# A change to a kernel

A Trainium2 kernel in raw Bass. Each change is traced through the code before it is run; then its result is given, and at the end why.

## The inputs

From the reference program:

~~~python
D_MODEL = 1024
BATCH = 1
SEQ = 256
DEPTH = 2
LRU_WIDTH = D_MODEL // 2
LRU_HEADS = 8
LRU_HEAD_DIM = LRU_WIDTH // LRU_HEADS
CONV_WIDTH = 4
LRU_C = 8.0
RWKV_WIDTH = D_MODEL // 2
RWKV_HEAD_DIM = 64
RWKV_HEADS = RWKV_WIDTH // RWKV_HEAD_DIM
DECAY_LORA = 64
AAA_LORA = 64
GATE_LORA = 128
RWKV_IN = 3 * RWKV_WIDTH + DECAY_LORA + AAA_LORA + GATE_LORA
EVEN_IN = 2 * LRU_WIDTH + RWKV_IN
GN_EPS = 64e-5
DIFF_HEAD_DIM = 64
DIFF_HEADS = D_MODEL // (2 * DIFF_HEAD_DIM)
DIFF_V_DIM = 2 * DIFF_HEAD_DIM
QKV_DIM = 2 * DIFF_HEADS * 2 * DIFF_HEAD_DIM + DIFF_HEADS * DIFF_V_DIM
ROPE_DIM = DIFF_HEAD_DIM // 4
ROPE_THETA = 500000.0
Q_BLOCK = 128
FFN_DIM = 2816
N_EXPERTS = 8
TOP_K = 2
EXPERT_DIM = 3584
RMS_EPS = 1e-6
F32 = jnp.float32
HEAD_DIM = 64
H_MLA = 8
H_MOBA = 8
MLA_WIDTH = H_MLA * HEAD_DIM
MOBA_WIDTH = H_MOBA * HEAD_DIM
D_MIX = MLA_WIDTH + MOBA_WIDTH
Q_LORA = 256
KV_LORA = 128
NOPE_DIM = 64
ROPE_DIM_2 = 32
V_DIM = HEAD_DIM
QK_DIM = NOPE_DIM + ROPE_DIM_2
def setup_inputs(seed=0):
    out = dict(first_inputs(seed))
    for name, value in second_inputs(seed + 1).items():
        if name != "x":
            out[name + "_2"] = value
    return out
def setup_inputs(seed=0):
    import zlib
    import numpy as np
    out = dict(_drawn_inputs(seed))
    spreads = {}
    factors = {'e_gate_a_b': 8.0,
     'e_gate_x_b': 8.0,
     'e_k_k': 5.003,
     'e_k_a': 2.867,
     'e_gn_w': 3.784,
     'e_gn_b': 3.861,
     'o_k_norm': 3.204,
     'o_lambda_q1': 2.719,
     'o_subln': 4.035,
     'norm_g_2': 8.0,
     'b_ada_2': 8.0,
     'mla_q_norm_g_2': 8.0,
     'mla_w_uq_2': 2.847,
     'mla_kv_norm_g_2': 8.0,
     'mla_q_g_2': 8.0,
     'mla_k_g_2': 8.0,
     'moba_q_g_2': 8.0,
     'moba_k_g_2': 8.0,
     'rel_bias_2': 4.944}
    for name, (base, spread) in spreads.items():
        noise = np.random.default_rng([zlib.crc32(name.encode()), seed]).standard_normal(out[name].shape)
        drawn = base * np.exp(spread * noise) if base else spread * noise
        out[name] = __import__('jax').numpy.asarray(drawn.astype(out[name].dtype))
    for name, factor in factors.items():
        out[name] = (out[name] * factor).astype(out[name].dtype)
    return out
~~~

## The kernel

This version passes the check below. Parts that the changes do not touch are left out, as marked.

~~~python
import math
from contextlib import ExitStack
import numpy as np
import concourse.bass as bass
from concourse import mybir
F32 = mybir.dt.float32
F32R = mybir.dt.float32r
I32 = mybir.dt.int32
U32 = mybir.dt.uint32
ALU = mybir.AluOpType
ACT = mybir.ActivationFunctionType
AX = mybir.AxisListType.X
P = 128
T = 256
TT = T // P
D = 1024
KD = D // P
# ... lines 18 to 37 left out
HEAD_PAIR = (2048, 0)
BASE_PAIRS = [(4096, 6144), (8192, 10240)]
FIRST_PAIRS = [(IN_BIG + 9728, IN_BIG + 11776), (IN_BIG + 13824, IN_BIG + 15872)]
FFN_PAIRS = [(IN_BIG, IN_BIG + 2048), (IN_BIG + 4096, IN_BIG + 6144)]
QKV_PAIRS = [(IN_BIG + 16384, IN_BIG + 18432), (IN_BIG + 20480, IN_BIG + 22528)]
# ... lines 43 to 107 left out
        self.bank = []
        self.index = {}
    def add(self, name, who, bank=None):
# ... lines 111 to 114 left out
        earlier = [j for j in range(i) if self.bank[j] == self.bank[i]]
# ... lines 116 to 121 left out
FFN_CHUNKS = [(0, FFN % BANK)] + [(FFN % BANK + c * BANK, BANK) for c in range(FFN // BANK)]
LEVELS = (2, 4, 8, 16, 32)
ADA_W = 2048
# ... lines 125 to 130 left out
    add = plan.add
# ... lines 132 to 194 left out
    last = len(FFN_CHUNKS) - 1
# ... lines 196 to 325 left out
        self.before = []
# ... lines 327 to 352 left out
def make_halves(I):
    halves = Halves()
    base, qkv, head = BASE_PAIRS, QKV_PAIRS, HEAD_PAIR
# ... lines 356 to 376 left out
    for c in QKV_ORDER:
        halves.over_k(("qkv", c), I["o_w_qkv"][0], c * BANK, BANK, ("qkv", c, TT - 1))
    for j in range(2):
        for c in range(2):
            src = I["o_w_o"][0][j * W:(j + 1) * W, c * BANK:(c + 1) * BANK].rearrange("(k p) n -> p k n", p=P)
            halves.add(("w_o", c, j), [KD // 2, BANK], src, ("w_o", c, TT - 1) if j else None)
    z0, z1 = Z_PAIRS
    b0, b1 = base
    for l in range(DEPTH2):
# ... lines 386 to 397 left out
        for j in (1, 0):
            for c in range(2):
                src = I["w_out_2"][l][j * W:(j + 1) * W, c * BANK:(c + 1) * BANK].rearrange("(k p) n -> p k n", p=P)
                halves.add(("wo2", l, c, j), [KD // 2, BANK], src, None if j else ("w_out", l, c, TT - 1))
# ... lines 402 to 431 left out
class Chain:
    def __init__(self, eng, own):
        self.eng, self.own, self.made = eng, own, {}
    def __call__(self, instruction, to=None):
        sem = self.own if to is None else to
# ... lines 437 to 446 left out
def build(nc, I, consts, buckets, out):
# ... lines 448 to 450 left out
    with ctx:
# ... lines 452 to 465 left out
        XT = sb("XT", [P, KD, T])
        YT = sb("YT", [P, KD, T])
        BIAS = sb("BIAS", [P, NE, T])
        big_base = nc.sbuf_base
        assert xn_base % 8192 == 0 and xt_base % 8192 == 0 and big_base % 8192 == 0
# ... lines 471 to 473 left out
        ROUTER = sb("ROUTER", [P, KD, NE])
# ... lines 475 to 478 left out
        bank = ctx.enter_context(nc.psum_tensor("bank", [P, 8 * BANK], F32))
        banks = [bank[:, i * BANK:(i + 1) * BANK] for i in range(8)]
        def R(at, n):
            assert at + n <= 25930
            return BIG[:, 12288 + at:12288 + at + n]
        def cst(name):
            at, n = WHERE[name]
            return CST[:, at:at + n]
# ... lines 487 to 490 left out
        def small(n):
            small_at[0] += n
            assert small_at[0] <= 768
            return SM[:, small_at[0] - n:small_at[0]]
        IDENT = cst("ident")
        filled = sem("bank_filled")
# ... lines 497 to 505 left out
        ada_used = sem("ada_slot_used")
# ... lines 507 to 599 left out
        def fill(pe, name):
            i = PLAN.index[name]
            before = PLAN.emptied_before(i)
            if before is not None:
                pe.wait_ge(emptied[before[0]], before[1])
            return banks[PLAN.bank[i]]
# ... lines 606 to 681 left out
        ADAW = [R(10240 + ADA_W * i, ADA_W) for i in range(ADA_SLOTS)]
        ADAS = [R(16384, ADA_W), R(8192, ADA_W), R(14336, ADA_W)]
# ... lines 684 to 686 left out
        XGH = v3(split_part("expert_x_high", 12288 + 16384, 1024), KD)
        XGL = v3(split_part("expert_x_low", 12288 + 17408, 1024), KD)
# ... lines 689 to 699 left out
        XTH = v3(split_part("x_high", 0, 2048, xn_base), KD)
        XTL = v3(split_part("x_low", 0, 2048, xt_base), KD)
# ... lines 702 to 775 left out
        s_cc = small(KD)
        s_mod = small(48)
        s_gs = small(KD)
# ... lines 779 to 782 left out
        for c in range(EC + 1):
            for kind, c_ in (("G", c), ("Up", c), ("Dn", c - 1)):
# ... lines 785 to 788 left out
        assert N_SPLIT % E_SLOTS == 0
# ... lines 790 to 797 left out
        for c in range(EC + 1):
# ... lines 799 to 809 left out
            if c < EC:
                for h in range(halves_of(c)):
                    E_PLAN.add(("Up", c, h), "v")
# ... lines 813 to 819 left out
        def e_at(kind, c, j=None):
            return E_TILES.index((kind, c, last_of(c) if j is None else j))
# ... lines 822 to 862 left out
        def expert_loads(sp):
            wait_used(sp, halves.index["qkv", QKV_ORDER[5], 1])
# ... lines 865 to 887 left out
        def _(sp):
            sp.dma_start(X[:, :, :], I["x"][0].rearrange("(m p) d -> p m d", p=P)).then_inc(x_loaded, 16)
            sp.dma_start(CST[:, 0:P], consts[:, 0:P]).then_inc(ident_loaded, 16)
            for i, (name, dims, src, at) in enumerate(halves.rows):
                if name == ("G", 0, 0):
                    sp.wait_ge(yT_ready, 1)
                elif name == ("qkv", QKV_ORDER[2], 0):
                    sp.wait_ge(filled, PLAN.filled(("hT", len(FFN_CHUNKS) - 1, 1)))
                elif name == ("qkv", QKV_ORDER[2], 1):
# ... lines 897 to 908 left out
                if halves.before[i] is not None:
# ... lines 910 to 918 left out
        def _(pool):
# ... lines 920 to 943 left out
            assert len(loads) == N_SMALL
# ... lines 945 to 961 left out
            def modulation_weights(first, end):
                for q in range(first, end):
                    i, k = divmod(q, KD)
                    if q >= ADA_SLOTS:
                        pool.wait_ge(ada_used, q - ADA_SLOTS + 1)
                    for h in range(2):
                        l, n0 = divmod(i * ADA_W + h * 1024, 3 * D)
# ... lines 969 to 971 left out
            pool.wait_ge(filled, PLAN.filled(("Up", 0, 1)))
            modulation_weights(0, ADA * KD)
# ... lines 974 to 985 left out
        def _(pe):
            mm = nc.tensor.matmul
# ... lines 988 to 996 left out
            def x_scaled(n, tag):
                pe.wait_ge(rms_diag, n)
                for u in range(4):
                    b = fill(pe, (tag, "xT", u))
                    for k in range(2):
                        for m in range(TT):
                            d = 2 * u + k
                            last = mm(b[:, (2 * k + m) * P:(2 * k + m + 1) * P],
                                      X[:, m, d * P:(d + 1) * P], DIAG[:, m, :], start=True, stop=True)
                    last.then_inc(filled, 1)
            def product(name, lhs, w, n, kt):
                b = fill(pe, name)
# ... lines 1009 to 1021 stand in the diff
                        ready(j)
                    high, low = split_half(pe, tile + (j,))
                    for m in range(TT):
                        if (j, m) == (0, 1) and between is not None:
                            between()
                        t = slice(m * P, (m + 1) * P)
                        for k in range(4):
# ... lines 1029 to 1035 stand in the diff
                for u in range(units):
                    b = fill(pe, name + (u,))
                    for rows, at, a in src(u):
                        last = nc.tensor.transpose(b[0:rows, at:at + P], a, IDENT)
                    last.then_inc(filled, 1)
            def mod_gate(l):
                for n in range(2):
                    b = fill(pe, ("mod_gate", l, n))
                    for j in range(4):
                        col = s_mod[:, 24 * l + 16 + 4 * n + j:24 * l + 17 + 4 * n + j]
                        last = mm(b[:, j * P:(j + 1) * P], col.broadcast_to([P, P]), IDENT, start=True, stop=True)
# ... lines 1047 to 1056 left out
            def w_in(c, j):
# ... lines 1058 to 1062 left out
                for u in units:
                    b = w_in_banks[u]
                    for i in range(2):
                        w = slice((2 * (u % 2) + i) * P, (2 * (u % 2) + i + 1) * P)
                        for k in range(4):
                            x = 4 * j + k
                            end = k == 3 and i == 1
                            signal = (filled if j else first_half_used if u == units[-1] else None) if end else None
                            three_passes(b[:, i * T:(i + 1) * T], high[:, k, w], XTH[:, x, :],
                                         low[:, k, w], XTL[:, x, :], x == 0 and i == 0, end and j == 1,
                                         signal, check=False)
            def lru_gates():
                pe.wait_ge(lru_w_loaded, 16 * 4)
                pe.wait_ge(conv_ready, 1)
                for u in range(4):
                    w = (GAW, GXW)[u // 2]
                    b = fill(pe, ("lru_gate", u))
                    for j in range(2):
                        c = 2 * (u % 2) + j
                        last = mm(b[:, j * T:(j + 1) * T], w[:, c, :], XC[:, c, :], start=True, stop=True)
                    last.then_inc(filled, 1)
            def loras():
                pe.wait_ge(small_loaded, 16 * N_SMALL)
                pe.wait_ge(lora_in, 2)
                for u in range(4):
# ... lines 1088 to 1090 left out
                    for j in range(2):
                        c = 2 * (u % 2) + j
                        last = mm(b[:, j * T:(j + 1) * T], WLA[rows, c * P:(c + 1) * P], src, start=True, stop=True)
                    last.then_inc(filled, 1)
            def gates_g():
                for u in range(2):
                    b = fill(pe, ("gate_g", u))
                    for j in range(2):
                        c = 2 * u + j
                        last = mm(b[:, j * T:(j + 1) * T], WG2[:, c * P:(c + 1) * P], SXG, start=True, stop=True)
                    last.then_inc(filled, 1)
            def key_sums():
# ... lines 1103 to 1105 left out
                for tt in range(TT):
                    for c in range(4):
                        at = 8 * tt + 2 * c
                        last = mm(b[:, at:at + 2], TMP[:, c, tt * P:(tt + 1) * P], cst("same_head")[:, 0:P:HALF],
                                  start=True, stop=True)
                last.then_inc(filled, 1)
            def key_norms():
                pe.wait_ge(key_roots, 1)
                for u in range(2):
                    b = fill(pe, ("key_norm", u))
                    for j in range(2):
                        for tt in range(TT):
                            at = (8 * tt + 2 * (2 * u + j)) * HALF
                            last = mm(b[:, j * T + tt * P:j * T + (tt + 1) * P], KX[:, at:at + P], IDENT,
                                      start=True, stop=True)
                    last.then_inc(filled, 1)
            def bonuses():
                pe.wait_ge(key_squares, 5)
                for u in range(2):
                    b = fill(pe, ("bonus", u))
                    for j in range(2):
                        last = mm(b[:, j * T:(j + 1) * T], cst("same_head"), TMP[:, 2 * u + j, :],
                                  start=True, stop=True)
                    last.then_inc(filled, 1)
            def rows_by_token(units):
                for u in units:
                    src = (KB, KT, PS[:, 8:12, :])[u // 2]
                    b = fill(pe, ("by_token", u))
# ... lines 1134 to 1155 left out
            def head_blocks(name, tt, lhs, rhs, n):
                b = [fill(pe, (name, tt, q)) for q in range(2)]
                for c in range(4):
                    for q in range(2):
                        for k in range(2):
                            r, t = slice(HALF * q, HALF * q + HALF), slice(tt * P + HALF * k, tt * P + HALF * k + HALF)
                            last = mm(b[q][HALF * k:HALF * k + HALF, c * n:(c + 1) * n], lhs(r, c, t), rhs(r, c, t),
# ... lines 1163 to 1174 left out
            for n, s in enumerate(LEVELS):
                for gr in range(4):
                    pe.wait_ge(inverse_in, 4 * n + gr + 1)
                    b = fill(pe, ("U", s, gr))
                    for i in range(4):
                        for r in chunks:
                            last = mm(b[r, i * HALF:(i + 1) * HALF], AM[r, 4 * gr + i, :], YI[r, 4 * gr + i, :],
                                      start=True, stop=True)
                    last.then_inc(filled, 1)
                for gr in range(4):
                    wait_taken(pe, ("U", s, gr))
                    for name in ("dY", "dX"):
# ... lines 1187 to 1189 left out
                        for i in range(4):
                            k = 4 * gr + i
                            lhs, rhs = (XI, UU) if name == "dY" else (UU, XI)
                            for r in chunks:
                                last = mm(b[r, i * HALF:(i + 1) * HALF], lhs[r, k, :], rhs[r, k, :],
# ... lines 1195 to 1197 left out
            mm(b[0:NE, 0:BIAS_ROW], s_relb[0:32, :], BUCK[0:32, :], start=True, stop=True).then_inc(filled, 1)
            def from_values(tt):
                for name, w in (("ZV", 0), ("OV", 1)):
                    b = fill(pe, (name, tt))
                    for h in range(8):
                        for r in chunks:
                            last = mm(b[r, h * 64:(h + 1) * 64], CB2[r, at_head(tt, h), w * HALF:(w + 1) * HALF],
# ... lines 1205 to 1208 left out
            for c in range(4):
# ... lines 1210 to 1212 left out
                def from_state(b, w, start, stop):
                    for p, q, ch, at in heads:
                        last = mm(b[q][r, p * HALF:(p + 1) * HALF], QR[ch, p, w, t0], ST[c % 2][ch, p, :],
# ... lines 1216 to 1228 left out
                for h, (p, q, ch, at) in enumerate(heads):
                    last = mm(b[r, at], YI[r, at_head(tt, h), :], z[r, at], start=h == 0, stop=h == 7,
# ... lines 1231 to 1235 left out
                if c < 3:
                    b = fill(pe, ("dS", c))
                    for p, q, ch, at in heads:
                        to = b[ch, p * HALF:(p + 1) * HALF]
                        mm(to, TMK[r, tt, at], SAN[r, at], start=True, stop=False, skip_group_check=True)
                        last = mm(to, TMT[r, tt, at], TMV[r, tt, at], start=False, stop=True, skip_group_check=True)
                    last.then_inc(filled, 1)
                for h, (p, q, ch, at) in enumerate(heads):
                    last = mm(out[q][r, p * HALF:(p + 1) * HALF], B1T[r, at_head(tt, h), :], SAN[r, at],
# ... lines 1245 to 1248 left out
            def w_out_half(c, j, between=None):
# ... lines 1250 to 1252 left out
                for m in range(TT):
                    if m and between is not None:
                        between()
                    t = slice(m * P, (m + 1) * P)
                    for k in range(4):
                        x = 4 * j + k
                        signal = (filled if j else first_half_used if m else None) if k == 3 else None
                        three_passes(w_out_banks[c][m], XTH[:, x, t], high[:, k, :], XTL[:, x, t], low[:, k, :],
                                     x == 0, x == KD - 1, signal)
# ... lines 1262 to 1276 left out
            w_out_half(0, 1)
            w_out_half(1, 1, first_columns_after_w_out)
            def second_columns(tag, row):
                wait_taken(pe, row)
                x_columns(tag, 1)
            def ffn_hidden(c):
                for m in range(TT):
                    b = fill(pe, ("hT", c, m))
                    wait_taken(pe, ("Up", c, m))
# ... lines 1286 to 1298 stand in the diff
                high, low = split_half(pe, ("Dn", c, n))
                for m in range(TT):
                    if m and between is not None:
# ... lines 1302 to 1308 stand in the diff
                         None if c else lambda: second_columns("ffn", ("w_out", 1, 1)))
# ... lines 1310 to 1323 stand in the diff
                x_columns("mix1", 0)
            ffn_down(last_c, 1, first_columns)
            for c in QKV_ORDER[:3]:
# ... lines 1327 to 1333 stand in the diff
                high, low = split_half(pe, name + (j,))
                t = slice(m * P, (m + 1) * P)
# ... lines 1336 to 1345 stand in the diff
                    b = fill(pe, ("qkT", u))
                    for j in range(2):
                        at = u % 4 // 2 * D + (4 * hf + u % 2 * 2 + j) * P
                        for m in range(TT):
                            last = nc.tensor.transpose(b[:, (2 * j + m) * P:(2 * j + m + 1) * P],
                                                       QKVB[:, m, at:at + P], IDENT)
                    last.then_inc(filled, 1)
                for u in (4 * hf + 2, 4 * hf + 3):
                    wait_taken(pe, ("qkT", u))
            def scores(u):
                qk = QKT[u // 4]
                b = [fill(pe, ("diff", "scores", u, c)) for c in range(2)]
                for m in range(TT):
                    w = (m + 1) * P
                    for c in range(2):
                        r = slice(64 * c, 64 * c + 64)
                        done = mm(b[c][:, m * P:m * P + w], qk[r, u % 4, m * P:(m + 1) * P], qk[r, 4 + u % 4, 0:w],
# ... lines 1363 to 1372 left out
            def values(u):
                wait_taken(pe, ("diff", "weightsT", u, 1))
                for m in range(TT):
                    b = fill(pe, ("diff", "values", u, m))
                    for c in range(2):
                        for k in range(m + 1):
                            last = mm(b[:, c * (P + 1):(c + 1) * (P + 1)], PT[:, u % 2, c, m + k, :], DIFF_V[k][:, u, :],
                                      start=k == 0, stop=k == m)
                    last.then_inc(filled, 1)
            def o_to_channels(units):
                pe.wait_ge(o_scaled, units[0] // 2 + 1)
                for u in units:
                    b = fill(pe, ("oT", u))
                    for j in range(2):
                        for m in range(TT):
# ... lines 1388 to 1395 stand in the diff
            scores(0)
            scores(1)
            for n in range(8, 12):
                qkv_unit(n)
            heads_to_channels(1)
            for u in range(UNITS + 1):
                if u < UNITS - 2:
                    scores(u + 2)
# ... lines 1404 to 1410 left out
            for c, j, m in W_O_UNITS:
                unit(("w_o", c), j, m)
            wait_taken(pe, ("mod", 2))
# ... lines 1414 to 1416 left out
            unit(("w_o", 0), 1, 0)
            unit(("w_o", 0), 1, 1)
            unit(("w_o", 1), 1, 0)
            wait_taken(pe, ("w_o", 0, 1))
            x_columns("moe", 0)
            unit(("w_o", 1), 1, 1)
# ... lines 1423 to 1427 left out
            def routed(m, ks):
                for k in ks:
                    last = mm(logits[:, m * NE:(m + 1) * NE], XT[:, k, m * P:(m + 1) * P], ROUTER[:, k, :],
                              start=(m, k) == (0, 0), stop=(m, k) == (TT - 1, KD - 1), skip_group_check=True)
# ... lines 1432 to 1439 left out
            routed(0, range(4, KD))
            routed(1, range(4, KD)).then_inc(filled, 1)
            b = fill(pe, "places")
            pe.wait_ge(choices, 1)
            for at, parts in ((0, (("before", 0),)), (NE, (("ones", 0), ("before", 1))),
                              (2 * NE, (("ones", 0), ("ones", 1)))):
                for i, (a, m) in enumerate(parts):
                    last = mm(b[:, at:at + NE], cst(a), s_mask[:, m, :], start=i == 0, stop=i == len(parts) - 1)
# ... lines 1448 to 1450 left out
            def gathered(it, b_of):
                for u in range(2):
                    b = b_of(u)
                    for k in range(4):
                        d = 4 * u + k
                        for m in range(TT):
                            last = mm(b[:, k * P:(k + 1) * P], XN[:, m, d * P:(d + 1) * P], PSEL[:, m, :],
                                      start=m == 0, stop=m == TT - 1)
                    last.then_inc(m_filled, 1)
            def scattered(it):
                for n in range(2):
                    for m in range(TT):
                        b = e_fill(pe, it, ("Y", m, n))
                        pe.wait_ge(ye_low, it * 2 + (n + 1))
                        mm(b, E_PT[:, m, :], YEH[:, n, :], start=True, stop=False)
                        mm(b, E_PT[:, m, :], YEL[:, n, :], start=False, stop=True).then_inc(m_filled, 1)
# ... lines 1467 to 1469 left out
            def item(it, first=False):
# ... lines 1471 to 1475 left out
                def expert_product(kind, c):
# ... lines 1477 to 1480 left out
                    for j in range(last_of(c) + 1):
                        high, low = e_split_tile((kind, c, j))
                        kk = 2048 // E_CHUNKS[c]
                        for h in range(hs):
                            for k in range(kk):
                                x = kk * j + k
                                signal = None
                                if k == kk - 1:
                                    signal = m_filled if j == last_of(c) else m_first if h == hs - 1 else None
                                n = slice(h * BANK, (h + 1) * BANK)
                                three_passes(b[h], XGH[:, x, :], high[:, k, n], XGL[:, x, :], low[:, k, n],
                                             x == 0, x == KD - 1, signal)
                def expert_down(c, tiles):
                    e_wait_taken(pe, it, ("hT", c, halves_of(c) - 1))
                    for j in tiles:
                        high, low = e_split_tile(("Dn", c, j))
                        for n in range(2):
                            for k in range(2):
                                x = 2 * j + k
                                cols = slice(n * BANK, (n + 1) * BANK)
                                three_passes(banks[E_BANKS + n][:, :],
# ... lines 1502 to 1505 left out
                def expert_hidden(c):
                    for h in range(halves_of(c)):
                        b = e_fill(pe, it, ("hT", c, h))
                        e_wait_taken(pe, it, ("Up", c, h))
# ... lines 1510 to 1512 left out
                for c in range(EC):
# ... lines 1514 to 1526 left out
                    expert_product("Up", c)
# ... lines 1528 to 1545 left out
            for l in range(DEPTH2):
                x_scaled(2 + l, ("h", l))
                def z_chunk(c, ready=None):
                    by_token(("z", l, c), ("z", l, c), HEAD0 if c == 0 else BANK, ready)
# ... lines 1550 to 1561 left out
                def scores(u):
                    g = u % 4
                    b = [fill(pe, ("pair", l, "scores", u, c)) for c in range(2)]
                    for m in range(TT):
                        q = slice(m * P, (m + 1) * P)
                        w = (m + 1) * P
                        for c in range(2):
# ... lines 1569 to 1573 left out
                            done = mm(b[c][:, m * P:m * P + w], queries, keys, start=True, stop=True)
# ... lines 1575 to 1584 left out
                def values(u):
# ... lines 1586 to 1588 left out
                    for m in range(TT):
                        for c in range(2):
                            h = 2 * g + c
                            at = (2 * m + c) * 65
                            for k in range(m + 1):
                                v_ = MOBA_V[k][:, h, :] if u < 4 else KV[:, k, h * P + 63:(h + 1) * P]
                                last = mm(b[:, at:at + 65], PT2[:, u % 2, c, m + k, :], v_, start=k == 0, stop=k == m)
# ... lines 1596 to 1606 left out
                def out_product(c, j):
                    high, low = split_half(pe, ("wo2", l, c, j))
                    for m in range(TT):
# ... lines 1610 to 1612 left out
                        for k in range(4):
                            x = 4 * j + k
                            signal = (first_half_used if m else None) if j else filled
                            three_passes(out_banks[c, m], XTH[:, x, t], high[:, k, :], XTL[:, x, t], low[:, k, :],
                                         x == 4, x == 3, signal if k == 3 else None)
# ... lines 1618 to 1663 left out
        def _(v):
# ... lines 1665 to 1693 left out
            def x_out(tag, gain=None, shift=None, units=range(4)):
                for u in units:
# ... lines 1696 to 1698 left out
                    if gain is None:
                        d2 = slice(2 * u, 2 * u + 2)
                        V(tt_(XTL[:, d2, :], b.rearrange("p (g t) -> p g t", g=2), XTH[:, d2, :].bitcast(F32), SUB), ev)
                        continue
                    for k in range(2):
# ... lines 1704 to 1706 left out
                        if shift is None:
                            V(stt(XTL[:, i, :], src, gain(i), XTH[:, i, :].bitcast(F32), MUL, SUB), to)
                        else:
                            V(ts(XT[:, i, :], src, gain(i), shift(i), MUL, ADD))
                            V(tt_(XTL[:, i, :], XT[:, i, :], XTH[:, i, :].bitcast(F32), SUB), to)
# ... lines 1712 to 1744 left out
            def rotations():
# ... lines 1746 to 1748 left out
                for i, (at, w, f) in enumerate(((0, 8, "freq1"), (8, 8, "freq1"), (16, 16, "freq2"), (32, 16, "freq2"))):
                    V(ts(s_ang[:, at:at + w], cst(f), s_posf[:, i:i + 1], None, MUL))
# ... lines 1751 to 1791 left out
            def decay_sums():
                wait_taken(v, ("lora", 3))
                for c in range(4):
                    V(d.tensor_tensor_scan(CW[:, c, :], cst("restart"), TMP[:, c, :], 0.0, MUL, ADD),
# ... lines 1796 to 1866 left out
            for tt in range(TT):
                take(v, ("AB", tt, 1))
                x = bank[:, 4 * tt * BANK:(4 * tt + 2) * BANK].rearrange("p (i w t) -> p i w t", w=2, t=HALF)
                V(tt_(YI[:, blocks_of(tt), :], x[:, :, 0, :], bc(cst("join1_up"), 1, [P, 8, HALF]), MUL))
                V.twice(tt_(B1T[:, blocks_of(tt), :], x[:, :, 1, :], bc(cst("until_chunk"), 1, [P, 8, HALF]), MUL), ev)
# ... lines 1872 to 1874 left out
            def join(s, gr):
                q = slice(4 * gr, 4 * gr + 4)
                V(tt_(AM[:, q, :], AL[:, q, :], bc(cst(f"join{s}"), 1, [P, 4, HALF]), MUL), inverse_in)
            for tt in range(TT):
# ... lines 1879 to 1881 left out
                after = cst("after_chunk").unsqueeze(1).unsqueeze(1).broadcast_to([P, 2, 4, HALF])
                V.twice(tt_(AL[:, q, :].rearrange("p (q c) t -> p q c t", q=2),
                            x.rearrange("p q (c t) -> p q c t", c=4), after, MUL), ev)
                V(tt_(XI[:, q, :], AL[:, q, :], bc(cst("join1"), 1, [P, 8, HALF]), MUL))
                V(tt_(XI[:, q, :], bc(cst("ident_chunk"), 1, [P, 8, HALF]), XI[:, q, :], SUB))
                V(tt_(YI[:, q, :], bc(cst("ident_chunk"), 1, [P, 8, HALF]), YI[:, q, :], SUB))
# ... lines 1888 to 1906 left out
            def y_lows(c):
                x_lows[0] += 1
                v.wait_ge(x_high, x_lows[0])
                V(tt_(XTL[:, c:c + 4, :], YT[:, c:c + 4, :], XTH[:, c:c + 4, :].bitcast(F32), SUB), y_low)
# ... lines 1911 to 1987 left out
            V(tt_(BIAS[:, :, :], BIAS[:, :, :], bc(cst("future"), 1, [P, NE, T]), ADD))
            ada_done = [0]
            def ada(n):
                for q in range(ada_done[0], ada_done[0] + n):
                    i, k = divmod(q, KD)
                    w_ = ADAW[q % ADA_SLOTS]
                    v.wait_ge(ada_loaded[q % ADA_SLOTS], 32 * (q // ADA_SLOTS + 1))
                    if k == 0:
                        v.wait_ge(c_silu, 1)
                        V(ts(ADAS[i], w_, s_cc[:, 0:1], None, MUL), ada_used)
                    else:
                        V(stt(ADAS[i], w_, s_cc[:, k:k + 1], ADAS[i], MUL, ADD), ada_used)
                    ada_done[0] = q + 1
            def modulation(i):
                n = ADA_W // P
                V(tt_(s_mod[:, n * i:n * i + n], take(v, ("mod", i))[:, 0:n], prms("b_ada_2", n, n * i), ADD), ev)
            def hidden_low(c):
                kt = FFN_CHUNKS[c][1] // P
                for m in range(TT):
                    b = take(v, ("hT", c, m))[:, 0:kt * P].rearrange("p (k s) -> p k s", s=P)
                    x_lows[0] += 1
                    v.wait_ge(x_high, x_lows[0])
                    V(tt_(HTL[c % 2][:, m, 0:kt, :], b, HTH[c % 2][:, m, 0:kt, :].bitcast(F32), SUB), ev)
            def down(c, n):
                for m in range(TT):
                    x = X[:, m, n * BANK:(n + 1) * BANK]
                    V(tt_(x, x, take(v, ("Dn", c, n, m)), ADD), ev)
            last_c = len(FFN_CHUNKS) - 1
            for c, (_, w) in enumerate(FFN_CHUNKS):
                low(2)
                if c:
# ... lines 2019 to 2031 stand in the diff
                    V(stt(HH[:, m, 0:w], b[:, 0:w], s_rs[1][:, m:m + 1], SIL[:, m, 0:w], MUL, MUL), ev)
                low()
                if c:
# ... lines 2035 to 2043 stand in the diff
            down(last_c, 0)
            low()
            x1 = X[:, 0, BANK:]
            V(tt_(x1, x1, take(v, ("Dn", last_c, 1, 0)), ADD), ev)
            x_out(("mix1", "xT"), lambda i: prm("o_ln_mix", i), units=(0, 1))
            x1 = X[:, 1, BANK:]
            V(tt_(x1, x1, take(v, ("Dn", last_c, 1, 1)), ADD), ev)
            low()
            x_out(("mix1", "xT"), lambda i: prm("o_ln_mix", i), units=(2, 3))
# ... lines 2053 to 2056 left out
            def tile(n):
                order = [("qkv", c, j) for c in QKV_ORDER for j in range(2)]
# ... lines 2059 to 2066 left out
            def qkv_out(c):
                b = take(v, ("qkv", c, 1))
# ... lines 2069 to 2075 left out
            def sums(hf, q):
# ... lines 2077 to 2100 left out
            future = cst("future")[:, P:].unsqueeze(1).unsqueeze(1).broadcast_to([P, 2, 2, P])
# ... lines 2102 to 2139 left out
            sums(0, 0)
# ... lines 2141 to 2144 left out
            sums(0, 1)
# ... lines 2146 to 2149 left out
            modulation(2)
            heads_out(0)
            for i in range(6):
# ... lines 2153 to 2157 left out
                if i == 3:
                    sums(1, 0)
# ... lines 2160 to 2162 left out
            sums(1, 1)
# ... lines 2164 to 2206 left out
            V(d.tensor_copy(s_item[:, 0:NE], cst("count8")))
# ... lines 2208 to 2225 left out
            for k in range(2):
                V(tt_(s_oh[:, k], bc(cst("count8"), 1, shape), bc(s_ixf[:, :, k], 2, shape), ALU.is_equal))
# ... lines 2228 to 2230 left out
            def selected(column):
                for m in range(TT):
                    ts(PSEL[:, m, :], cst("count128"), 1.0, column(m), ADD, ALU.is_equal).then_inc(m_places, 1)
# ... lines 2234 to 2238 left out
            V(d.tensor_tensor_scan(s_rank, cst("ones")[:, 0:NE], s_over, 0.0, MUL, ADD))
# ... lines 2240 to 2252 left out
            V(tt_(PICK, bc(s_rank, 1, one), bc(cst("count8")[:, 0:extra], 2, one), ALU.is_equal))
            V(tt_(PICK, PICK, bc(s_over, 1, one), MUL))
            V(tt_(PICKED, PICK, bc(cst("count8"), 1, one), MUL))
# ... lines 2256 to 2283 left out
            def item(it, low_through, first=False):
# ... lines 2285 to 2293 left out
                for c in range(EC):
# ... lines 2295 to 2306 left out
                    low_through(e_at("Up", c) + 3)
                    for h in range(halves_of(c)):
                        b = e_take(v, it, ("Up", c, h))
# ... lines 2310 to 2486 left out
        def _(act):
# ... lines 2488 to 2494 left out
            def x_out(tag, gain=None, shift=None, units=range(4)):
                for u in units:
                    b = take(act, tag + (u,))
                    if gain is None:
                        A(f(XTH[:, 2 * u:2 * u + 2, :], b.rearrange("p (g t) -> p g t", g=2), ACT.Copy), x_high)
                        continue
                    for k in range(2):
                        i = 2 * u + k
                        A(f(XTH[:, i, :], b[:, k * T:(k + 1) * T], ACT.Copy if shift is None else ACT.Identity,
                            bias=0.0 if shift is None else shift(i), scale=gain(i)), x_high if k else None)
# ... lines 2505 to 2517 left out
            def root(n, ready, to, a):
                act.wait_ge(ready, n)
# ... lines 2520 to 2543 left out
            def token_rows(u):
                A(f((TMK, TMT, TMV)[u // 2][:, u % 2, :], take(act, ("by_token", u)), ACT.Copy), ea)
# ... lines 2546 to 2585 left out
            A(f(s_cc, PRM[:, PARAM_AT["c_2"]:PARAM_AT["c_2"] + KD], ACT.Silu), c_silu)
# ... lines 2587 to 2612 left out
            for c in range(4):
# ... lines 2614 to 2621 left out
                if c == 1:
                    act.wait_ge(lru_done, 1)
                    A(f(XTH[:, 0:4, :], YT[:, 0:4, :], ACT.Copy), x_high)
# ... lines 2625 to 2627 left out
            A(f(XTH[:, 4:8, :], YT[:, 4:8, :], ACT.Copy), x_high)
# ... lines 2629 to 2640 left out
            def hidden_high(c):
                kt = FFN_CHUNKS[c][1] // P
                for m in range(TT):
                    b = take(act, ("hT", c, m))[:, 0:kt * P].rearrange("p (k s) -> p k s", s=P)
                    A(f(HTH[c % 2][:, m, 0:kt, :], b, ACT.Copy), x_high)
            last_c = len(FFN_CHUNKS) - 1
            for c, (_, w) in enumerate(FFN_CHUNKS):
# ... lines 2648 to 2650 left out
                for m in range(TT):
                    b = take(act, ("G", c, m))
                    if c:
                        wait_taken(act, ("Up", c - 1, m))
# ... lines 2655 to 2658 left out
                if c < last_c:
                    high(2)
            hidden_high(last_c)
            high(3)
            x_out(("mix1", "xT"), lambda i: prm("o_ln_mix", i), units=(0, 1))
            wait_taken(act, ("Dn", last_c, 0, 1))
            x_squares(2, 0)
            high()
            wait_taken(act, ("Dn", last_c, 1, 1))
# ... lines 2668 to 2682 left out
            def head_squares(hf, q):
                c = 2 * q + hf
                wait_taken(act, ("qkv", c, 1))
# ... lines 2686 to 2796 left out
            def item(it, high_through, first=False):
# ... lines 2798 to 2804 left out
                for c in range(EC):
# ... lines 2806 to 2809 left out
                    for h in range(halves_of(c)):
                        b = e_take(act, it, ("G", c, h))
                        if c:
                            e_wait_taken(act, it, ("Up", c - 1, h))
# ... lines 2814 to 2960 left out
~~~

## The check

Each version is built for the chip and then run in the instruction-level simulator with its race detector on. The run must end, and the outputs must be finite and agree with the reference within bounds. A version can fail by a data race, a semaphore race, a deadlock, NaN or inf, wrong values, a read of memory that it has not written, or a refusal by the build. The simulator fills memory that was never written with NaN and refuses most reads of bytes that still belong to an earlier tile. The race detector takes semaphore waits and drains, with what follows from them, as order. Queue order serves between TensorE's matmuls and transposes, except in the row-tile case below; on another engine it does not order a compute instruction's write after an earlier compute instruction's read, whatever the distance. It also counts as data races, when nothing orders them, two engines on one PSUM bank and 32-partition quadrant, reads included; two matmuls from different row tiles of one tiling mode into one bank and quadrant; and two Pool instructions in which different Q7 cores both read or both write the same 16 partitions, the cores being counted from each operand's start partition. A wait on an engine's compute instruction covers its earlier compute instructions. Most reads of SBUF or PSUM bytes last written under another tensor's name are refused, padding included.

## Change 1, to the kernel above

~~~diff
--- before.py
+++ after.py
@@ -1009,13 +1009,27 @@
                 for k in range(kt):
                     last = mm(b[:, 0:n], lhs(k), w[:, k, :], start=k == 0, stop=k == kt - 1)
                 last.then_inc(filled, 1)
-            def three_passes(b, high_l, high_r, low_l, low_r, start, stop, signal=None, check=True):
+            sum_banks = {}
+            def modulation_opened(i):
+                pe.wait_ge(ada_used, KD * (i + 1))
+                sum_banks[i] = fill(pe, ("mod", i))
+            def modulation_sums(i, columns):
+                for j in columns:
+                    last = mm(sum_banks[i][:, j:j + 1], ADAS[i][:, j * P:(j + 1) * P], cst("ones")[:, 0:1],
+                              start=True, stop=True)
+                    if j == ADA_W // P - 1:
+                        last.then_inc(filled, 1)
+            def three_passes(b, high_l, high_r, low_l, low_r, start, stop, signal=None, check=True, sums=None, columns=()):
                 mm(b, high_l, high_r, start=start, stop=False, skip_group_check=not check)
+                if sums is not None:
+                    modulation_sums(sums, columns[:len(columns) // 2])
                 mm(b, low_l, high_r, start=False, stop=False, skip_group_check=not check)
+                if sums is not None:
+                    modulation_sums(sums, columns[len(columns) // 2:])
                 last = mm(b, high_l, low_r, start=False, stop=stop, skip_group_check=not check)
                 if signal is not None:
                     last.then_inc(signal, 1)
-            def by_token(name, tile, n, ready=None, between=None):
+            def by_token(name, tile, n, ready=None, between=None, sums=None):
                 b = [fill(pe, name + (m,))[:, 0:n] for m in range(TT)]
                 for j in range(2):
                     if ready is not None:
@@ -1029,7 +1043,8 @@
                             x = 4 * j + k
                             signal = (filled if j else first_half_used if m else None) if k == 3 else None
                             three_passes(b[m], XTH[:, x, t], high[:, k, :], XTL[:, x, t], low[:, k, :],
-                                         x == 0, x == KD - 1, signal)
+                                         x == 0, x == KD - 1, signal, sums=None if j else sums,
+                                         columns=range(8 * m + 2 * k, 8 * m + 2 * k + 2))
             def transposed(tag):
                 return lambda j: wait_taken(pe, tag + (2 * j + 1,))
             def to_channels(name, units, src):
@@ -1286,13 +1301,7 @@
                     for k in range(FFN_CHUNKS[c][1] // P):
                         last = nc.tensor.transpose(b[:, k * P:(k + 1) * P], HH[:, m, k * P:(k + 1) * P], IDENT)
                     last.then_inc(filled, 1)
-            def modulation(i):
-                pe.wait_ge(ada_used, KD * (i + 1))
-                b = fill(pe, ("mod", i))
-                for j in range(ADA_W // P):
-                    last = mm(b[:, j:j + 1], ADAS[i][:, j * P:(j + 1) * P], cst("ones")[:, 0:1], start=True, stop=True)
-                last.then_inc(filled, 1)
-            def ffn_down(c, n, between=None):
+            def ffn_down(c, n, between=None, sums=None):
                 kt = FFN_CHUNKS[c][1] // P
                 b = [fill(pe, ("Dn", c, n, m)) for m in range(TT)]
                 wait_taken(pe, ("hT", c, 1))
@@ -1302,7 +1311,8 @@
                         between()
                     for k in range(kt):
                         three_passes(b[m], HTH[c % 2][:, m, k, :], high[:, k, :], HTL[c % 2][:, m, k, :], low[:, k, :],
-                                     k == 0, k == kt - 1, filled if k == kt - 1 else None)
+                                     k == 0, k == kt - 1, filled if k == kt - 1 else None,
+                                     sums=None if m else sums, columns=range(4 * k, 4 * k + 4))
             last_c = len(FFN_CHUNKS) - 1
             for c, (_, w) in enumerate(FFN_CHUNKS):
                 by_token(("G", c), ("G", c), w, None if c else transposed(("ffn", "xT")),
@@ -1310,14 +1320,14 @@
                 if c:
                     ffn_hidden(c - 1)
                 if c == last_c - 1:
-                    modulation(0)
-                by_token(("Up", c), ("Up", c), w)
+                    modulation_opened(0)
+                by_token(("Up", c), ("Up", c), w, sums=0 if c == last_c - 1 else None)
                 if c:
                     ffn_down(c - 1, 0)
                     if c == last_c:
                         ffn_hidden(c)
-                        modulation(1)
-                    ffn_down(c - 1, 1)
+                        modulation_opened(1)
+                    ffn_down(c - 1, 1, sums=1 if c == last_c else None)
             ffn_down(last_c, 0)
             def first_columns():
                 wait_taken(pe, ("Dn", last_c, 0, 1))
@@ -1327,7 +1337,7 @@
                 by_token(("qkv", c), ("qkv", c), BANK, None if c else transposed(("mix1", "xT")),
                          None if c else lambda: second_columns("mix1", ("Dn", last_c, 1, 1)))
             open_banks = {}
-            def unit(name, j, m, signal_half=True):
+            def unit(name, j, m, sums=None):
                 if j == 0:
                     open_banks[name, m] = fill(pe, name + (m,))
                 b = open_banks[name, m]
@@ -1336,10 +1346,11 @@
                 for k in range(4):
                     x = 4 * j + k
                     signal = (filled if j else first_half_used if m else None) if k == 3 else None
-                    three_passes(b, XTH[:, x, t], high[:, k, :], XTL[:, x, t], low[:, k, :], x == 0, x == KD - 1, signal)
-            def qkv_unit(n):
+                    three_passes(b, XTH[:, x, t], high[:, k, :], XTL[:, x, t], low[:, k, :], x == 0, x == KD - 1, signal,
+                                 sums=sums, columns=range(4 * k, 4 * k + 4))
+            def qkv_unit(n, sums=None):
                 c, j, m = QKV_UNITS[n]
-                unit(("qkv", c), j, m)
+                unit(("qkv", c), j, m, sums)
             def heads_to_channels(hf):
                 pe.wait_ge(diff_ready, hf + 1)
                 for u in range(4 * hf, 4 * hf + 4):
@@ -1388,8 +1399,8 @@
                             last = nc.tensor.transpose(b[:, (2 * j + m) * P:(2 * j + m + 1) * P],
                                                        OA[:, m, (2 * u + j) * P:(2 * u + j + 1) * P], IDENT)
                     last.then_inc(filled, 1)
-            qkv_unit(0)
-            modulation(2)
+            modulation_opened(2)
+            qkv_unit(0, 2)
             heads_to_channels(0)
             for n in range(1, 8):
                 qkv_unit(n)
@@ -2019,13 +2030,13 @@
                     hidden_low(c - 1)
                 else:
                     v.wait_ge(inverse_rms, 2)
-                if c == last_c - 1:
-                    modulation(0)
                 if c:
                     ada(1)
                 low()
                 if c:
                     ada(1)
+                if c == last_c - 1:
+                    modulation(0)
                 for m in range(TT):
                     b = take(v, ("Up", c, m))
                     wait_taken(v, ("G", c, m))
@@ -2035,9 +2046,10 @@
                     down(c - 1, 0)
                     if c == last_c:
                         hidden_low(c)
-                        modulation(1)
                     low()
                     ada(1)
+                    if c == last_c:
+                        modulation(1)
                     down(c - 1, 1)
                     low()
                     ada(1 if c == 1 else 2)
~~~

### Trace

1. The diff, in order.
 - `modulation_opened(i)` waits `ada_used` and fills ("mod", i). `modulation_sums` issues single-column matmuls from ADAS[i] and puts `filled` on column 15.
 - `three_passes` gains `sums`/`columns` and issues half the columns after pass 1 and half after pass 2.
 - `by_token` passes 2 columns per (m, k) when j=0.
 - The old PE `modulation` goes. `ffn_down` passes 4 columns per k when m=0.
 - The FFN loop opens mod 0 before Up(4) and mod 1 before Dn(4,1).
 - `unit` swaps `signal_half` for `sums`; `qkv_unit(0, 2)` follows `modulation_opened(2)`.
 - On Vector, `modulation(0)` moves after two `ada(1)` and a `low()`; `modulation(1)` moves after `low()` and `ada(1)`.

2. Columns. FFN is 2816 and BANK 512, so FFN_CHUNKS has widths 256, 512 ×5 and last_c=5. ADA_W // P = 16.
 - mod 0: Up(4), j=0. m=0,k=0 gives 0,1; m=0,k=3 gives 6,7; m=1,k=0 gives 8,9; m=1,k=3 gives 14,15. For j=1, `None if j else sums` is None. All 16 come once.
 - mod 1: `ffn_down(4, 1)`, kt = 512 // 128 = 4, m=0: k=0 gives 0..3, k=3 gives 12..15.
 - mod 2: one unit with four k gives 0..15.
 - sums=0 is a valid index, and the test is `is not None`, so zero is not mistaken for absent.

3. Does `filled` still count in plan order? Before, mod 0 counted ahead of Up(4,0). Now column 15 comes in half j=0, while Up signals `filled` only for j=1, so mod 0 still comes first. For mod 1, column 15 is issued after pass 2 of m=0,k=3, and `filled` for Dn(4,1,0) is on pass 3: still first. For mod 2, unit 0 was run before modulation 2 in the old code. If that unit is j=0, m=0, its signal is None; a j=0 unit never signals `filled`. `QKV_UNITS` is unprinted, but `unit` fills a bank only at j=0, so the first unit must be j=0. Matmuls complete in program order, per the Trainium skill's TensorE page, so the increments land in the same sequence.

4. Does the open mod bank mix with the host product's bank? `sum_banks[i]` and `b[m]` are separate plan entries. The Trainium skill's PSUM page says `first_mm` clears bits across the whole bank and quadrants written, not the data. Each mod column is a single start/stop matmul, so clearing earlier columns' bits is harmless. The host product is harmed only if it shares the bank. The plan's bank choices are left out. If mod 0 and Up(4,m) shared a bank, `fill` of Up would wait on emptying a bank whose sums come later, and would hang. For mod 2 the old code already held qkv's bank open across modulation, so those differ. For mod 0 and mod 1, the neighbours are consecutive fills among eight banks; no printed line puts them together. This stays a small residue.

5. Is Vector moved far enough to avoid a cycle at mod 0? The sums now need Up(4,0) split. On Vector, the old order took mod 0 after `low(2)`, then ran one `low()` and took Up(4). Taking Up(4) requires Up(4,0) and Up(4,1) lows, so those were made by that `low()`. The new order puts `modulation(0)` after the same `low()`. Both lows are therefore issued before Vector waits for mod 0. That `low()` may need an earlier tile slot released by PE: G(4) products are before the opening, and Up(4,0) itself needs no take of mod 0. The suspected cycle closes on the moved line.

6. Same question at mod 1: the sums need Dn(4,1) split. In the old code, `low()` and `ada(1)` stood between `modulation(1)` and `down(4, 1)`, whose take needs that split. Now `modulation(1)` follows them. `hidden_low(5)` remains first and PE runs `ffn_hidden(5)` before opening mod 1. Scalar's printed work takes hT and G and waits on Up; none of it waits on mod 1.

7. Does an `ada_used` wait precede its supply? Vector's ada counts: c=1 gives 4, c=2..5 give 5 each, total 24. PE at c=4 needs 8; after c=3 the count is 14. PE at c=5 needs 16; after c=4 it is 19. mod 2 needs 24, reached at the end of c=5, before any `qkv_out` on Vector. Pool's reloads wait on `ada_used`, not on mod.

8. mod 2 now fills before unit 0. Could emptying its bank depend on unit 0? A unit with j=0, m=0 signals nothing, so no engine could be waiting on it; were it m=1, it would signal only `first_half_used`. Vector reaches `modulation(2)` after `sums(0, 1)` and the earlier lows that unit 0 already needed in the old order. No new wait enters there.

9. Are Vector's `ev` counts still in order? Old c=4: hT(3), mod 0, Up(4). New: the same, since `ada` increments `ada_used`, and `hidden_low` precedes. Old c=5: Dn(4,0), hT(5), mod 1, Dn(4,1). New: the same order, with no printed `ev` step passed over.

10. ADAS is read later. Who overwrites it? Vector passes q=14,15 in c=4 (ADAS[1]) before taking mod 0, and q=16 (first write of ADAS[2]) only after Up(4) is taken, as before. In c=5, q=19 or later adds to ADAS[2] while PE reads ADAS[1]: R(14336..16384) against R(8192..10240), disjoint. A load that waits on mod's `filled`, or on anything PE signalled after it, still waits for column 15. `first_half_used` for Up(4) is on m=1,k=3 pass 3, after columns 14 and 15. The sp waits in lines 897–908 are left out; the counts they could use keep their meaning.

11. Operand legality and names. The matmul on ADAS and `cst("ones")[:, 0:1]` is the old one moved. `unit` loses `signal_half`, which its printed body never read; the printed callers do not pass it, and the hidden ones cannot be checked. PE's `modulation` has no printed caller left on PE; Vector has its own function of that name.

12. Weighing. Column cover, signal order, `ev` order and supply of `ada_used` all close. The riskiest new access is PE holding mod 0 open while waiting for Up(4,0)'s split; it closes on Vector's `low()` standing before `modulation(0)`. The residue is unprinted bank assignment and unprinted load gates. The forecast is a pass.

Verdict before the run: it passes the check (chance of passing: 85 in 100).

### Result

The version passed the check. It also gave the right result on a Trainium2 chip.

## Why change 1 passed

A near version failed with a data race:

~~~text
PsumBankConflict: PSUM bank conflict (core 0): DVE READ(bank) and the earlier PE WRITE(bank) both use PSUM bank 4, partitions 0-31, and nothing orders them: the earlier instruction is PE instruction #2364 and engine DVE is only synchronized with PE instructions through #2347.
Prior Instruction I-3654 :  PE Matmult out=[dt.float32@bank_set+2062:[[4096, 128], [1, 1]]] in=[dt.float32@CST_set+640:[[1888, 128], [1, 1]], dt.float32@BIG_set+22272:[[38218, 128], [1, 128]]] start_tensor_calc=True stop_tensor_calc=True tile_size=(128, 128) tile_position=(0, 0) 
[cut]
~~~

From that version to this one (the hunks that bear on the fault; 4 others are left out):

~~~diff
--- before.py
+++ after.py
@@ -1010,20 +1010,25 @@
                     last = mm(b[:, 0:n], lhs(k), w[:, k, :], start=k == 0, stop=k == kt - 1)
                 last.then_inc(filled, 1)
-            sums_left = []
-            def modulation_sum():
-                if sums_left:
-                    i, b, j = sums_left.pop(0)
-                    last = mm(b[:, j:j + 1], ADAS[i][:, j * P:(j + 1) * P], cst("ones")[:, 0:1], start=True, stop=True)
+            sum_banks = {}
+            def modulation_opened(i):
+                pe.wait_ge(ada_used, KD * (i + 1))
+                sum_banks[i] = fill(pe, ("mod", i))
+            def modulation_sums(i, columns):
+                for j in columns:
+                    last = mm(sum_banks[i][:, j:j + 1], ADAS[i][:, j * P:(j + 1) * P], cst("ones")[:, 0:1],
+                              start=True, stop=True)
                     if j == ADA_W // P - 1:
                         last.then_inc(filled, 1)
-            def three_passes(b, high_l, high_r, low_l, low_r, start, stop, signal=None, check=True):
+            def three_passes(b, high_l, high_r, low_l, low_r, start, stop, signal=None, check=True, sums=None, columns=()):
                 mm(b, high_l, high_r, start=start, stop=False, skip_group_check=not check)
-                modulation_sum()
+                if sums is not None:
+                    modulation_sums(sums, columns[:len(columns) // 2])
                 mm(b, low_l, high_r, start=False, stop=False, skip_group_check=not check)
-                modulation_sum()
+                if sums is not None:
+                    modulation_sums(sums, columns[len(columns) // 2:])
                 last = mm(b, high_l, low_r, start=False, stop=stop, skip_group_check=not check)
                 if signal is not None:
                     last.then_inc(signal, 1)
-            def by_token(name, tile, n, ready=None, between=None):
+            def by_token(name, tile, n, ready=None, between=None, sums=None):
                 b = [fill(pe, name + (m,))[:, 0:n] for m in range(TT)]
                 for j in range(2):
@@ -1296,13 +1302,5 @@
                         last = nc.tensor.transpose(b[:, k * P:(k + 1) * P], HH[:, m, k * P:(k + 1) * P], IDENT)
                     last.then_inc(filled, 1)
-            def modulation(i):
-                pe.wait_ge(ada_used, KD * (i + 1))
-                b = fill(pe, ("mod", i))
-                assert not sums_left
-                sums_left.extend((i, b, j) for j in range(ADA_W // P))
-            def modulation_sums_done():
-                while sums_left:
-                    modulation_sum()
-            def ffn_down(c, n, between=None):
+            def ffn_down(c, n, between=None, sums=None):
                 kt = FFN_CHUNKS[c][1] // P
                 b = [fill(pe, ("Dn", c, n, m)) for m in range(TT)]
@@ -1314,5 +1312,6 @@
                     for k in range(kt):
                         three_passes(b[m], HTH[c % 2][:, m, k, :], high[:, k, :], HTL[c % 2][:, m, k, :], low[:, k, :],
-                                     k == 0, k == kt - 1, filled if k == kt - 1 else None)
+                                     k == 0, k == kt - 1, filled if k == kt - 1 else None,
+                                     sums=None if m else sums, columns=range(4 * k, 4 * k + 4))
             last_c = len(FFN_CHUNKS) - 1
             for c, (_, w) in enumerate(FFN_CHUNKS):
@@ -1322,12 +1321,12 @@
                     ffn_hidden(c - 1)
                 if c == last_c - 1:
-                    modulation(0)
-                by_token(("Up", c), ("Up", c), w)
+                    modulation_opened(0)
+                by_token(("Up", c), ("Up", c), w, sums=0 if c == last_c - 1 else None)
                 if c:
                     ffn_down(c - 1, 0)
                     if c == last_c:
                         ffn_hidden(c)
-                        modulation(1)
-                    ffn_down(c - 1, 1)
+                        modulation_opened(1)
+                    ffn_down(c - 1, 1, sums=1 if c == last_c else None)
             ffn_down(last_c, 0)
             def first_columns():
@@ -2032,6 +2031,4 @@
                 else:
                     v.wait_ge(inverse_rms, 2)
-                if c == last_c - 1:
-                    modulation(0)
                 if c:
                     ada(1)
@@ -2039,4 +2036,6 @@
                 if c:
                     ada(1)
+                if c == last_c - 1:
+                    modulation(0)
                 for m in range(TT):
                     b = take(v, ("Up", c, m))
@@ -2048,7 +2047,8 @@
                     if c == last_c:
                         hidden_low(c)
-                        modulation(1)
                     low()
                     ada(1)
+                    if c == last_c:
+                        modulation(1)
                     down(c - 1, 1)
                     low()
~~~

The place most easily broken is mod 1's `filled` increment: it must precede that of ("Dn", 4, 1, 0), because waits go by plan counts. The line that keeps this is `sums=None if m else sums, columns=range(4 * k, 4 * k + 4)`. All 16 columns fall within m=0, and column 15 precedes the last pass that signals the first Dn bank.

The near version popped one column after each of the first two passes. Dn(4,1) has kt=4, so m=0 issued only columns 0..7 and then signalled `filled`; columns 8..15 came in m=1. Vector's wait for mod 1 could thus be met by the first Dn bank's increment.

The message fits exactly. `bank_set+2062` is column 14 of bank 4 (2048 + 14). `BIG_set+22272` is 12288 + 8192 + 14·128, which is ADAS[1]. From m=0's final pass to column 14 there are 17 matmuls (three groups of five, one pass, the column): 2347 + 17 = 2364.

The deciding rule comes from the check and the message: two engines on one PSUM bank and quadrant need an order. The Trainium skill's PSUM page calls such a collision a hardware error. The near version on a chip: not run.

The trace in hindsight. Step 3 decided it: column 15 comes after pass 2 of m=0, k=3, while "`filled` for Dn(4,1,0) is on pass 3".

Step 5 is false where it says "The suspected cycle closes on the moved line"; its bound, that both Up(4) lows are made no later than that `low()`, holds. The near version had Vector take mod 0 before that call, with all 16 sums inside Up(4)'s j=0, yet Vector reached mod 1. Up(4,0)'s low was therefore made earlier, and no cycle stood at mod 0 even without the move. Step 12 leans on this to name its riskiest access; the signal order at mod 1 was the sharper risk.

Steps 3, 4, 5 and 10 rested partly on left-out lines: `QKV_UNITS`, bank choices, `low`, load gates. The pass settles those doubts for the simulator, and the chip result was right too.

To carry over. When matmuls that end in a counted semaphore increment are spread through another product, count how many fit before that product's own first increment, and check that the last one comes before it whenever the plan numbers it first.
